# A change to a kernel

A Trainium2 kernel in Tile. Each change is traced through the code before it is run; then its result is given, and at the end why.

## The inputs

From the reference program:

~~~python
D_MODEL = 1024
BATCH = 1
SEQ = 512
DEPTH = 1
D_HEAD = 64
NSA_HEADS = 8
NSA_KV_HEADS = 2
NSA_GROUP = NSA_HEADS // NSA_KV_HEADS
D_NSA = NSA_HEADS * D_HEAD
D_KV = NSA_KV_HEADS * D_HEAD
N_BRANCH = 3
N_GATES = NSA_HEADS * N_BRANCH
CMP_BLOCK = 32
CMP_STRIDE = 16
CMP_HIDDEN = 256
SEL_BLOCK = 64
SEL_TOPK = 16
WINDOW = 512
Q_BLOCK = 64
GMLP_GROUPS = 8
GMLP_GROUP_DIM = 64
D_GMLP = GMLP_GROUPS * GMLP_GROUP_DIM
CHUNK = 128
D_MIX = D_NSA + D_GMLP
D_PROJ = D_NSA + 6 * D_KV + N_GATES + 2 * D_GMLP
SPLITS = (D_NSA, D_NSA + D_KV, D_NSA + 2 * D_KV, D_NSA + 3 * D_KV, D_NSA + 4 * D_KV, D_NSA + 5 * D_KV, D_NSA + 6 * D_KV, D_NSA + 6 * D_KV + N_GATES)
REL_BUCKETS = 32
REL_MAX_DIST = 128
D_FF = 2816
CONV_WIDTH = 3
EPS = 1e-6
NEG_INF = -1e30
FORCED_SCORE = 1e4
_first_inputs = first_inputs
_narrow_inputs = first_inputs
DEPTH_2 = 2
CHUNK_2 = 64
Q_BLOCK_2 = 128
ROPE_THETA = 10000.0
RMS_EPS = 1e-6
A_HEADS = D_MODEL // 128
A_HEAD_DIM = 64
IDX_HEADS = 8
def setup_inputs(seed=0):
    out = dict(first_inputs(seed))
    for name, value in second_inputs(seed + 1).items():
        if name != "x":
            out[name + "_2"] = value
    for name, value in third_inputs(seed + 2).items():
        if name != "x":
            out[name + "_3"] = value
    return out
def setup_inputs(seed=0):
    import zlib
    import numpy as np
    out = dict(_drawn_inputs(seed))
    spreads = {}
    factors = {'cmp_b1_k': 3.767, 'k_norm_cmp': 2.838}
    for name, (base, spread) in spreads.items():
        noise = np.random.default_rng([zlib.crc32(name.encode()), seed]).standard_normal(out[name].shape)
        drawn = base * np.exp(spread * noise) if base else spread * noise
        out[name] = jnp.asarray(drawn.astype(out[name].dtype))
    for name, factor in factors.items():
        out[name] = (out[name] * factor).astype(out[name].dtype)
    return out
~~~

## The kernel

This version passes the check below. Parts that the changes do not touch are left out, as marked.

~~~python
import math
from collections import deque
from contextlib import ExitStack
from functools import partial
import numpy as np
import concourse.bacc as bacc
import concourse.bass as bass
import concourse.tile as tile
from concourse import mybir
from concourse.bass_utils import run_bass_kernel_spmd
F32 = mybir.dt.float32
F32R = mybir.dt.float32r
# ... lines 13 to 17 left out
P = 128
T = 512
KT = 8
NT = 4
# ... lines 22 to 49 left out
def prep(i):
# ... lines 51 to 72 left out
    kc, vc, ks, vs, kw, vw = (w[:, 512 + 128 * j : 640 + 128 * j] for j in range(6))
# ... lines 74 to 99 left out
    for s in "kv":
        d.add("pe" + s, np.tile(i["cmp_pe_" + s][0].T, (2, 1)))
# ... lines 102 to 109 left out
    sb = np.repeat(i["sgu_b"][0].reshape(4, 2, 1, P), 64, axis=2).transpose(1, 2, 0, 3).reshape(P, 512)
    a["b1_sgub"] = np.ascontiguousarray(sb)
    a["b1_c"], a["b1_d"], a["b1_e"] = c.array(), d.array(), e.array()
    for l in range(2):
        w = i["w_in_2"][l]
        qa, ka, va, iq, ik, iw, qb, kb, vb = np.split(w, np.cumsum([512, 512, 512, 256, 32, 8, 512, 512])[:8], axis=1)
        n = f"b2{l}_"
        a[n + "win"] = kpieces(np.concatenate([iq, ik, ik, ik, ik, qa, ka, qb, kb], 1))
        a[n + "wtA"] = kmajor(np.concatenate([iw, va[:, :256]], 1))
        a[n + "wtB"] = kmajor(va[:, 256:])
        a[n + "wtC"] = np.concatenate([kmajor(vb[:, :256]), kmajor(vb[:, 256:])], 1)
        a[n + "wout"] = kpieces(i["w_out_2"][l])
# ... lines 122 to 134 left out
    for dim in (64, 32):
        inv = np.float32(10000.0) ** (-np.arange(0, dim, 2, dtype=np.float32) / np.float32(dim))
        ang = (np.arange(T, dtype=np.float32)[:, None] * inv[None, :]).T
# ... lines 138 to 140 left out
    cm = np.zeros((P, T), np.float32)
# ... lines 142 to 144 left out
    z, xbc, dt, qkv, gz, ga, gb, gs, gg = np.split(
# ... lines 146 to 168 left out
class Build:
    def __init__(self, tc, aps, offs, ctx):
        self.tc, self.nc, self.aps, self.offs = tc, tc.nc, aps, offs
        self.ctx = ctx
# ... lines 173 to 179 stand in the diff
    def t(self, shape, tag=None, bufs=None, dt=F32, name="t"):
        nm = self.n(name)
        return self.sb.tile(shape, dt, name=nm, tag=tag or nm, bufs=bufs or 1)
    def make_slots(self, n):
        self.slots = deque(range(n))
        self.rings = {}
        self.owned = {}
    def t512(self, dt=F32, name="t"):
        k = self.slots.popleft()
        v = self.t([P, T], tag=f"slot{k}", dt=dt, name=name)
        self.owned[id(v)] = (v, k)
        return v
    def free(self, *items):
        for it in items:
            if isinstance(it, (list, tuple)):
                self.free(*it)
            elif it is not None:
                self.slots.append(self.owned.pop(id(it))[1])
    def tmp(self, dt=F32, name="tmp"):
        return self.t([P, T], tag="tmp", bufs=self.TMP, dt=dt, name=name)
    def set_ring(self, **kinds):
        for kind, n in kinds.items():
            self.slots.extend(self.rings.pop(kind, ()))
            if n:
                self.rings[kind] = deque(self.slots.popleft() for _ in range(n))
    def r512(self, kind, dt=F32):
        ring = self.rings[kind]
        ring.rotate(-1)
        return self.t([P, T], tag=f"slot{ring[-1]}", dt=dt, name=kind)
    def small(self, n, dt=F32, name="sm"):
        return self.t([P, n], tag=f"small{n}", bufs=8 if n <= 8 else 2, dt=dt, name=name)
    def banks(self, **kinds):
        self.bank = {k: deque(v) for k, v in kinds.items()}
    def pst(self, kind="mm", name="p"):
        ring = self.bank[kind]
        ring.rotate(-1)
        return self.ps.tile([P, T], F32, name=self.n(name), tag=f"bank{ring[-1]}", bufs=1)
# ... lines 217 to 220 left out
    def load_pack(self, name, shared=None):
        ap = self.aps[name]
        if shared is not None:
            shared.append(self.t512(name="pack"))
# ... lines 225 to 229 left out
    def load_piece(self, ap):
        nc = self.nc
        n = ap.shape[1]
        raw = self.t([P, 1024], tag="wraw", bufs=self.WR, name="wraw")[:, :n]
        nc.sync.dma_start(raw, ap)
        hi, lo = (self.t([P, 1024], tag=tg, bufs=self.WS, dt=F32R, name=tg)[:, :n] for tg in ("whi", "wlo"))
        nc.scalar.copy(hi, raw)
        nc.vector.tensor_tensor(lo, raw, hi.bitcast(F32), op=ALU.subtract)
        return hi, lo
    def split(self, src, name="s", tiles=None):
        hi = self.t512(F32R, name + "h") if tiles is None else tiles[0]
        lo = self.t512(F32R, name + "l") if tiles is None else tiles[1]
        self.nc.scalar.copy(hi, src)
# ... lines 243 to 279 stand in the diff
    def scores(self, q, k, qt, masks, mx, sm):
        nc = self.nc
        n = P * (qt + 1)
        out = [self.pst("s", "s") for _ in range(2)]
# ... lines 284 to 290 stand in the diff
            nc.vector.tensor_tensor_reduce(
                t[:, :n], out[g][:, :n], masks[g], 1.0, 3e38, op0=ALU.add, op1=ALU.min, accum_out=mx[:, g : g + 1]
            )
            nc.scalar.activation(
                t[:, :n], t[:, :n], AF.Exp, bias=mx[:, g : g + 1], scale=-1.0, accum_out=sm[:, g : g + 1]
            )
            tb.append(t)
        return tb
    def turned(self, t, qt):
        nc = self.nc
        n = P * (qt + 1)
# ... lines 302 to 308 stand in the diff
    def rsqrt(self, y, v):
        nc = self.nc
        n = v.shape[-1]
        ti = self.t([P, n], tag=f"rsi{n}", bufs=2, dt=I32, name="rsi")
# ... lines 313 to 315 left out
        for _ in range(3):
            nc.vector.scalar_tensor_tensor(u, v, -0.5, y, op0=ALU.mult, op1=ALU.mult)
            nc.vector.tensor_tensor(u, u, y, op=ALU.mult)
            nc.vector.scalar_tensor_tensor(y, u, 1.5, y, op0=ALU.add, op1=ALU.mult)
# ... lines 320 to 326 stand in the diff
        self.nc.vector.tensor_copy(e, cols.unsqueeze(3).to_broadcast([P, NT, 2, 64]))
        return self.bcast_cols(lambda tt: e[:, tt].rearrange("p h d -> p (h d)"), tag)
    def stat(self, scale=None, ways=1):
        return {"acc": [], "n": 0, "scale": scale, "ways": ways}
    def stat_add(self, st, k, src):
        nc = self.nc
        scale = 1.0 if st["scale"] is None else st["scale"][:, k : k + 1]
        accs, i = st["acc"], st["n"] % st["ways"]
        if len(accs) <= i:
            accs.append(self.t512(name="sqacc"))
            nc.scalar.activation(accs[i], src, AF.Square, scale=scale)
        else:
            sq = self.tmp(name="sq")
            nc.scalar.activation(sq, src, AF.Square, scale=scale)
            eng = nc.vector if i else nc.gpsimd
            eng.tensor_tensor(accs[i], accs[i], sq, op=ALU.add)
        st["n"] += 1
    def col_sums(self, *accs):
# ... lines 345 to 351 stand in the diff
        return ps[:, :NT]
    def stat_end(self, st):
        v = self.small(4)
        self.nc.vector.tensor_scalar(v, self.col_sums(*st["acc"]), 1.0 / 1024, EPS, op0=ALU.mult, op1=ALU.add)
        self.free(st["acc"])
        r = self.t([P, NT], tag="rcol", bufs=4, name="rcol")
        self.rsqrt(r, v)
        return r
    def bcast_row(self, r):
        pb = self.bcast_cols(lambda tt: r[:, tt : tt + 1].to_broadcast([P, P]))
# ... lines 362 to 364 left out
    def norm_in(self, x, g, hi, lo):
        self.nc.scalar.activation(hi, x, AF.Copy, scale=g)
        self.nc.vector.scalar_tensor_tensor(lo, x, g, hi.bitcast(F32), op0=ALU.mult, op1=ALU.subtract)
    def xg_tiles(self):
        return [(self.t512(F32R, "xh"), self.t512(F32R, "xl")) for _ in range(KT)]
    def block1(self, x, B, first, g_next, stats):
        nc, C = self.nc, self.C
        self.banks(mm=(0, 1, 2), at=(3, 4), hd=(5,), rel=(6,), qss=(7,))
        self.set_ring(cmp=4)
        win, wtok, wv = self.aps["b1_win"], self.aps["b1_wtok"], self.aps["b1_wv"]
        st = self.stat(ways=2)
        xg = self.xg_tiles()
        for k in range(KT):
            self.norm_in(x[k], B["g_attn"][:, k : k + 1], *xg[k])
        second = self.load_piece(win[1])
        for k in range(KT):
# ... lines 381 to 384 left out
        rcol = self.stat_end(st)
        rbc = self.bcast_row(rcol)
        def proj(m, piece=None):
            ps = self.lin_T(win[m], xg, piece=piece)
# ... lines 389 to 391 left out
        qk, pss = [], self.pst("qss", "qss")
        def proj_qk(m):
            qk.append(proj(2 + m))
            sq = self.tmp(name="qsq")
            nc.scalar.activation(sq, qk[m], AF.Square)
            for tt in range(NT):
                nc.tensor.matmul(
                    pss[:, tt * 12 + 2 * m : tt * 12 + 2 * m + 2], sq[:, tt * P : (tt + 1) * P], C["blk2"],
                    start=True, stop=True,
                )
        def windows(src, s):
            pe = D["pe" + s]
            j2 = lambda ap: ap.rearrange("p (j n) -> p j n", j=8)
            blk = [j2(self.r512("cmp")) for _ in range(2)]
# ... lines 406 to 414 left out
            return [self.split(b.rearrange("p j n -> p (j n)"), "blk") for b in blk]
        hts = []
        def hidden(blk, s):
            ps = self.pst("hd", "hid")
            w1 = self.aps["b1_cw1" + s]
            for c in range(4):
                w = self.load_piece(w1[:, c * 1024 : (c + 1) * 1024])
                for j in range(4):
                    jj = c * 4 + j
                    b = [p[:, jj % 8 * 64 : jj % 8 * 64 + 64] for p in blk[jj // 8]]
                    self.mm3(ps[:64, :256], b, [p[:, j * 256 : (j + 1) * 256] for p in w], jj == 0, jj == 15)
# ... lines 426 to 429 left out
            pt = self.pst("hd", "hT")
            for j in range(2):
                nc.tensor.transpose(pt[:, j * 64 : (j + 1) * 64], h2[:, j * P : (j + 1) * P], C["ident"][:64, :64])
# ... lines 433 to 444 left out
        ps = self.pst("hd", "kcmp")
# ... lines 446 to 451 left out
        ps = self.pst("hd", "kcss")
# ... lines 453 to 458 left out
        ps = self.pst("hd", "kcb")
        nc.tensor.matmul(ps[:, :64], rk[:64].to_broadcast([64, P]), C["ident"][:64, :64], start=True, stop=True)
# ... lines 461 to 527 left out
        qs, ks = [], []
# ... lines 529 to 535 left out
        self.banks(mm=(0, 1, 2), at=(3, 4), hd=(5,), rel=(6, 7))
        for qt in range(NT):
            nv = 8 * qt + 7
            for g in range(2):
                ps = self.pst("rel", "sc")
                hs, ts, ns = slice(64 * g, 64 * g + 64), slice(qt * P, (qt + 1) * P), slice(32 * g, 32 * g + nv + 1)
# ... lines 542 to 547 left out
                mx = self.small(4)
# ... lines 549 to 554 left out
                sm = self.small(4)
                for r in range(4):
                    nc.scalar.activation(
                        pc[:, r, :nv], pc[:, r, :nv], AF.Exp, bias=mx[:, r : r + 1], scale=-1.0,
                        accum_out=sm[:, r : r + 1],
# ... lines 560 to 568 left out
                pt = self.pst("hd", "pcT")
                nc.tensor.transpose(pt[:, :P], pc.rearrange("p r n -> p (r n)"), C["ident"])
# ... lines 571 to 573 left out
        ss, g2 = self.small(4), []
# ... lines 575 to 587 left out
        for tt in range(NT):
# ... lines 589 to 623 left out
        mix = [None] * KT
        self.banks(mm=(0, 1), s=(2, 3, 4), tr=(5, 6), o=(7,), at=(2, 3, 4))
        self.set_ring(cmp=0, stile=6, pts=6)
        for r in range(4):
            O = self.pst("o", "O")
            for g in range(2):
                nc.tensor.matmul(O[64 * g : 64 * g + 64], vpad[:, g, r], pcT[g], start=True, stop=False)
            for br in range(2):
                for qt in range(NT):
                    N = P * (qt + 1)
                    mx, sm, f = self.small(2), self.small(2), self.small(2)
                    tb = self.scores(
                        qs[r], ks[br], qt, [strip[4 * g + r][:, 384 - P * qt :] for g in range(2)], mx, sm
                    )
                    nc.vector.reciprocal(f, sm)
                    gsel = gate[:, qt].rearrange("p (g r b) -> p g r b", g=2, b=3)[:, :, r, 1 + br]
                    nc.vector.tensor_tensor(f, f, gsel, op=ALU.mult)
                    pts = []
                    for g in range(2):
                        nc.vector.tensor_scalar(tb[g][:, :N], tb[g][:, :N], f[:, g : g + 1], None, op0=ALU.mult)
                        pts.append(self.turned(tb[g], qt))
                    for kt in range(qt + 1):
                        for g in range(2):
                            nc.tensor.matmul(
                                O[64 * g : 64 * g + 64, qt * P : N],
                                vtok[kt][:, br * P + 64 * g : br * P + 64 * g + 64], pts[g][:, kt * P : (kt + 1) * P],
                                start=False, stop=br == 1 and qt == 3 and kt == 3,
                            )
            self.free(qs[r], strip[r], strip[4 + r])
            mix[r] = self.split(O, "o")
# ... lines 654 to 657 left out
            else:
                ms = ((0, 1, 2), (3, 4, 5), (6, 7))[r - 1]
                self.out_proj(x, self.aps["b1_wout"][:, :, 512:], mix[4:], None, [], ms)
        self.free(ks, pcT, vtk, vps, mix[4:])
        self.set_ring(stile=0, pts=0)
        mix = mix[:4]
        st = self.stat()
        hg = self.out_proj(x, self.aps["b1_wout"][:, :, :512], mix, B["g_ffn"], [st])
        self.free(mix)
# ... lines 667 to 669 left out
        def ff(f):
            cv = []
            for h in range(2):
# ... lines 673 to 676 left out
                o = self.tmp(name="cv")
                nc.scalar.activation(
                    o, up, AF.Identity, scale=cw(2), bias=B["conv_b"][:, 2 * f + h : 2 * f + h + 1]
                )
                for j in (1, 2):
                    late = o[:, j:]
                    nc.vector.scalar_tensor_tensor(late, up[:, : T - j], cw(2 - j), late, op0=ALU.mult, op1=ALU.add)
                cv.append(o)
            nc.scalar.activation(cv[1], cv[1], AF.Silu)
            nc.vector.tensor_tensor(cv[0], cv[0], cv[1], op=ALU.mult)
            return self.split(cv[0], "act")
# ... lines 688 to 690 left out
    def rope(self, ps, dim, cs, sn):
        nc = self.nc
        o, t = (self.r512("rope") for _ in range(2))
        nc.scalar.copy(o, ps)
        for p in range(0, P, dim):
            for a, b in ((p, p + dim // 2), (p + dim // 2, p)):
                nc.scalar.dma_start(t[a : a + dim // 2], o[b : b + dim // 2])
        nc.gpsimd.tensor_tensor(o, o, cs, op=ALU.mult)
        nc.vector.tensor_tensor(t, t, sn, op=ALU.mult)
        nc.gpsimd.tensor_tensor(o, o, t, op=ALU.add)
        return o
# ... lines 702 to 708 stand in the diff
        rbc = self.bcast_row(rcol)
        def table(name):
            t = self.t512(name="tab")
            nc.sync.dma_start(t, self.aps[name])
            nc.vector.tensor_tensor(t, t, rbc, op=ALU.mult)
            return t
# ... lines 715 to 722 stand in the diff
            nc.vector.tensor_scalar(
# ... lines 724 to 731 stand in the diff
            nc.vector.match_replace(sc, m8, sc, -3e38)
        for qt in range(1, NT):
            N = P * (qt + 1)
            sc = self.t512(name="isc")
            msl.append(sc)
# ... lines 737 to 743 stand in the diff
                else:
                    r = self.tmp(name="relu")
                    nc.scalar.activation(r[:, :N], ps[:, :N], AF.Relu)
                    nc.vector.scalar_tensor_tensor(sc[:, :N], r[:, :N], w, sc[:, :N], op0=ALU.mult, op1=ALU.add)
            nc.gpsimd.memset(sc[:64, N - 64 : N], -BIG)
            masks.append(sc[:, :N])
            top += [partial(top8, sc[:, :N]) for _ in range(16)]
            top.append(
# ... lines 752 to 762 stand in the diff
                A["wtC"][:, c * 2048 : (c + 1) * 2048], 256, xg,
                lambda tt, ps: nc.scalar.activation(
                    vB[tt][:, c * 256 : (c + 1) * 256], ps, AF.Copy, scale=rcol[:, tt : tt + 1]
                ),
            )
        lam_init = 0.8 - 0.6 * math.exp(-0.3 * l)
        lp = self.tmp(name="lam")
        nc.sync.dma_start(lp[:, :256], self.aps[f"b2{l}_lam"])
        nc.vector.tensor_tensor(lp[:, :128], lp[:, :128], lp[:, 128:256], op=ALU.mult)
        ls, nlam = self.small(2), self.t([P, 1], tag="nlam", bufs=2, name="nlam")
        nc.vector.tensor_reduce(ls, lp[:, :128].rearrange("p (a d) -> p a d", a=2), axis=AX.X, op=ALU.add)
        le = self.small(2)
        nc.scalar.activation(le, ls, AF.Exp)
# ... lines 776 to 864 stand in the diff
        st2 = self.stat()
        hg = self.out_proj(x, A["wout"][:, :, :512], mix, G[f"g_ffn{l}"], [st2])
        self.free(mix)
        rbc2 = self.bcast_row(self.stat_end(st2))
        return self.ffn(x, lambda f: self.swiglu(A["wup"], f, hg, rbc2), A["wdn"], hg, rbc2, g_next, stats)
    def conv4(self, m, ps, rbc, Q, out):
        nc = self.nc
        up = self.r512("cv")
        nc.vector.tensor_tensor(up, ps, rbc, op=ALU.mult)
        cw = lambda j: Q["cw"][:, 4 * m + j : 4 * m + j + 1]
        nc.scalar.activation(out, up, AF.Copy, scale=cw(3))
        for j in (1, 2, 3):
            late = out[:, j:]
            nc.vector.scalar_tensor_tensor(late, up[:, : T - j], cw(3 - j), late, op0=ALU.mult, op1=ALU.add)
# ... lines 879 to 883 left out
    def block3(self, x, xg, rcol, Q, g_next, stats):
        nc, C = self.nc, self.C
        mm = nc.tensor.matmul
        win = self.aps["b3_win"]
        c4 = lambda ap: ap.rearrange("p (c i) -> p c i", c=NT)
        ts = lambda tt: slice(tt * P, (tt + 1) * P)
        per_head = lambda ap, h: ap[:, :, h].unsqueeze(2).to_broadcast([P, NT, P])
        self.banks(mm=(0, 1), at=(2, 3), kk=(4, 5), ss=(6,), lv=(7,))
        self.set_ring(row=3, cv=3)
        rows = self.tc.dram_tile([56, T], F32, name="rows")
        rbc = self.bcast_row(rcol)
        def spread(r, c0=0):
            t = self.r512("row")
            full = rows[:, :]
            nc.sync.dma_start(t[:, c0:], bass.AP(full.tensor, full.offset + r * T + c0, [[0, P], [1, T - c0]]))
            return t
        def to_rows(cols, n, r0):
            ps = self.pst("at", "rows")
            for tt in range(NT):
                nc.tensor.transpose(ps[:n, ts(tt)], cols[:, tt], C["ident"])
            t = self.tmp(name="rowt")[:n]
            nc.scalar.copy(t, ps[:n])
            nc.sync.dma_start(rows[r0 : r0 + n, :], t)
        ps = self.pst("at")
        wh, wl = self.load_piece(self.aps["b3_wsm"])
        for k in range(KT):
            s = slice(k * 32, (k + 1) * 32)
            self.mm3(ps[:32], (wh[:, s], wl[:, s]), xg[k], k == 0, k == KT - 1)
        raw = self.tmp(name="sv")[:32]
        nc.scalar.copy(raw, ps[:32])
        ps = self.pst("at", "svT")
        for tt in range(NT):
            nc.tensor.transpose(ps[:, tt * 32 : tt * 32 + 32], raw[:, ts(tt)], C["ident"][:32, :32])
        as_cols = lambda t, n: t[:, : NT * n].rearrange("p (t c) -> p t c", t=NT)
        csl = [self.t512(name="cols") for _ in range(2)]
# ... lines 919 to 921 left out
        v, y, zz, z2 = (as_cols(self.tmp(name="sv"), n) for n in (32, 24, 24, 24))
        nc.vector.tensor_tensor(
            v, as_cols(ps, 32), rcol.unsqueeze(2).to_broadcast([P, NT, 32]), op=ALU.mult
        )
        nc.scalar.activation(betac, v[:, :, 24:], AF.Tanh, scale=0.5)
        nc.vector.tensor_scalar(betac, betac, 0.5, 0.5, op0=ALU.mult, op1=ALU.add)
        ea = self.small(24)
        nc.scalar.activation(ea, Q["alog"], AF.Exp)
        v = v[:, :, :24]
        all4 = lambda ap: ap.unsqueeze(1).to_broadcast([P, NT, 24])
        nc.vector.tensor_tensor(v, v, all4(Q["dtb"]), op=ALU.add)
        nc.scalar.activation(y, v, AF.Abs)
        nc.scalar.activation(y, y, AF.Exp, scale=-1.0)
        nc.vector.tensor_scalar(zz, y, 2.0, None, op0=ALU.add)
        nc.vector.reciprocal(zz, zz)
# ... lines 937 to 948 left out
        ps = self.pst("at", "cum")
# ... lines 950 to 956 left out
        ps = self.pst("at", "last")
        mm(cols(ps), C["ident"][:, 127:128].to_broadcast([P, P]), cum2, start=True, stop=True)
        nc.vector.tensor_tensor(eend, cols(ps), cumc, op=ALU.subtract)
# ... lines 960 to 977 left out
        AT, pss = {}, self.pst("ss", "kss")
        for h in range(8):
            k = self.conv4(8 + h, self.lin_T(win[8 + h], xg), rbc, Q, self.t512(name="k"))
            nc.sync.dma_start(dK[h], k)
            sq = self.tmp(name="ksq")
# ... lines 983 to 1043 left out
        def levels(h):
            Th, TTh = half_T[h]
            T3, TT3, A3 = c4(Th), c4(TTh), c4(AT[h])
            xs = self.tmp(name="xlev")
# ... lines 1048 to 1099 left out
        self.banks(mm=(0, 1), at=(2,), tr=(3,), o=(4, 6), yo=(5, 7))
# ... lines 1101 to 1117 left out
        for g in range(2):
            Bg, Cg = BC[g], BC[2 + g]
            xs = xsg[4 * g : 4 * g + 4]
            pt = self.pst("tr", "Bt")
            for tt in range(NT):
                nc.tensor.transpose(pt[:, ts(tt)], Bg[:, ts(tt)], C["ident"])
# ... lines 1124 to 1132 left out
            for tt in range(NT):
                pt = self.pst("tr", "xt")
                for m in range(4):
                    nc.tensor.transpose(pt[:, m * P : (m + 1) * P], xs[m][:, ts(tt)], C["ident"])
# ... lines 1137 to 1195 left out
        self.banks(mm=(0, 1), at=(4,), tr=(2, 3), pv=(5, 6), lv=(5, 6), o=(7,))
# ... lines 1197 to 1205 left out
        def delta(h, q, vt, zt):
            TT3 = c4(TT[h])
            kn, em, ge = self.t512(name="kn"), self.t512(name="em"), spread(40 + h, P)
            nc.sync.dma_start(kn, dK[h])
            nc.sync.dma_start(em, dE[h])
            pt = self.pst("tr", "vt")
            for tt in range(NT):
                nc.tensor.transpose(pt[:, ts(tt)], vt[:, ts(tt)], C["ident"])
            vb, kbe, kd = vt, self.t512(name="kbe"), self.t512(name="kd")
            nc.vector.tensor_tensor(c4(vb), c4(pt), per_head(vbs, h), op=ALU.mult)
            pt = self.pst("tr", "kt")
            for tt in range(NT):
                nc.tensor.transpose(pt[:, ts(tt)], kn[:, ts(tt)], C["ident"])
# ... lines 1219 to 1223 left out
            qk = em
            nc.vector.tensor_tensor(qk, ps, em, op=ALU.mult)
            sq = self.tmp(name="qsq")
# ... lines 1227 to 1235 left out
            O = self.pst("o", "O")
            S, ss = None, self.small(4)
            for tt in range(NT):
# ... lines 1239 to 1246 left out
                if tt < 3:
# ... lines 1248 to 1256 left out
                    S = S2
# ... lines 1258 to 1262 left out
            oT = self.tmp(name="oT")
            nc.vector.tensor_tensor(c4(oT), c4(O), r.unsqueeze(2).to_broadcast([P, NT, P]), op=ALU.mult)
            pt = self.pst("tr", "oT")
            for tt in range(NT):
                nc.tensor.transpose(pt[:, ts(tt)], oT[:, ts(tt)], C["ident"])
# ... lines 1268 to 1277 left out
        for m in range(KT):
# ... lines 1279 to 1285 left out
        for h in range(8):
# ... lines 1287 to 1289 left out
            if h >= 3:
                gates.append(gate(60 + len(gates)))
        while len(gates) < 8:
            gates.append(gate(60 + len(gates)))
        self.set_ring(row=0, cv=0)
        mg = []
        for m in range(KT):
# ... lines 1297 to 1299 left out
            pt = self.tmp(name="part")
            nc.sync.dma_start(pt, dP[m])
            nc.gpsimd.tensor_tensor(t, t, pt, op=ALU.add)
            mg.append(self.scaled(t, 0.5, "mg"))
        self.free(yg, xg, rbc, gates, csl)
        st2 = self.stat()
        hg = self.out_proj(x, self.aps["b3_wout"], mg, Q["g_ffn"], [st2])
# ... lines 1307 to 1311 left out
    def swiglu(self, w, f, hg, rbc):
        nc = self.nc
        pg = self.lin_T(w[2 * f], hg)
        g = self.tmp(name="g")
# ... lines 1316 to 1320 left out
        return self.split(g, "act")
    def ffn(self, x, ff, wdn, hg, rbc, g_next, stats):
        h = FF // 2
        act = [ff(f) for f in range(h)]
        self.out_proj(x, wdn[:, :, : h * P], act, None, [])
# ... lines 1326 to 1328 left out
        r = self.out_proj(x, wdn[:, :, h * P :], act, g_next, stats)
        self.free(act)
        return r
    def out_proj(self, x, w, xs, g, stats, ms=range(KT)):
        nc = self.nc
        hg = []
        for m in ms:
            ps = self.lin_T(w[m], xs)
            nc.vector.tensor_tensor(x[m], x[m], ps, op=ALU.add)
            if g is not None:
                t = (self.t512(F32R, "xh"), self.t512(F32R, "xl"))
                self.norm_in(x[m], g[:, m : m + 1], *t)
                hg.append(t)
            for st in stats:
                self.stat_add(st, m, x[m])
        return hg
    def gelu2(self, x, out):
        nc = self.nc
        nc.scalar.activation(out, x, AF.Square)
        nc.vector.scalar_tensor_tensor(out, out, 1.0 / 0.044715, x, op0=ALU.add, op1=ALU.mult)
# ... lines 1349 to 1357 stand in the diff
        b.TMP, b.WR, b.WS = 4, 4, 3
        b.banks(mm=(0, 1), at=(2, 3, 4), s=(2, 3, 4), tr=(5, 6), o=(7,))
        nc = tc.nc
        b.make_slots(NS)
        x = [b.t([P, T], name=f"x{k}") for k in range(KT)]
        if stage in (1, 3):
            B = b.load_pack("b1_c")
            first = b.load_piece(aps["b1_win"][0])
            for k in range(KT):
                nc.sync.dma_start(x[k], aps["xT"][:, k])
            b.C, G, Q = (b.load_pack(n) for n in ("cst", "b2_c", "b3_c"))
            st = b.stat()
            xg = b.block1(x, B, first, G["g_mix0"], [st])
        else:
            b.C, G, Q = (b.load_pack(n) for n in ("cst", "b2_c", "b3_c"))
            for k in range(KT):
                nc.sync.dma_start(x[k], aps["xT"][:, k])
        if stage == 2:
            st = b.stat()
            xg = b.xg_tiles()
            for k in range(KT):
                b.norm_in(x[k], G["g_mix0"][:, k : k + 1], *xg[k])
                b.stat_add(st, k, x[k])
        if stage in (2, 3):
            st1 = b.stat()
            xg = b.block2(0, x, xg, st, G, G["g_mix1"], [st1])
            st2 = b.stat()
            gfm = b.t([P, KT], name="gfm")
            nc.vector.tensor_tensor(gfm, G["g_final"], Q["g_mix"], op=ALU.mult)
            st3 = b.stat(G["g_final"])
            xg = b.block2(1, x, xg, st1, G, gfm, [st2, st3])
            r1 = b.stat_end(st2)
            v, r2 = b.small(4), b.small(4)
# ... lines 1391 to 1397 left out
            for k in range(KT):
                nc.vector.scalar_tensor_tensor(x[k], x[k], G["g_final"][:, k : k + 1], rbc, op0=ALU.mult, op1=ALU.mult)
            b.free(rbc)
        if stage in (3, 4):
            if stage == 4:
                st = b.stat()
                xg = b.xg_tiles()
                for k in range(KT):
                    b.norm_in(x[k], Q["g_mix"][:, k : k + 1], *xg[k])
# ... lines 1407 to 1409 left out
            b.block3(x, xg, r2, Q, None, [st])
            rbc = b.bcast_row(b.stat_end(st))
            for k in range(KT):
                nc.vector.scalar_tensor_tensor(x[k], x[k], Q["g_out"][:, k : k + 1], rbc, op0=ALU.mult, op1=ALU.mult)
        for k in range(KT):
            nc.sync.dma_start(out[:, k], x[k])
def kernel(**inputs):
    arrays, offs = prep(inputs)
    nc = bacc.Bacc("TRN2", target_bir_lowering=False, num_devices=1)
    aps, feed = {}, {}
    for name, a in arrays.items():
        feed["in_" + name] = a
        aps[name] = nc.dram_tensor("in_" + name, a.shape, mybir.dt.from_np(a.dtype), kind="ExternalInput").ap()
    out = nc.dram_tensor("out_y", (P, KT, T), F32, kind="ExternalOutput").ap()
    with tile.TileContext(nc) as tc:
        build(tc, aps, offs, out)
    r = run_bass_kernel_spmd(nc, [feed], core_ids=[0])
    y = np.asarray(r.results[0]["out_y"])
    return np.ascontiguousarray(y.transpose(2, 1, 0).reshape(1, T, KT * P))
~~~

## The check

Each version is built for the chip and then run in the instruction-level simulator with its race detector on. The run must end, and the outputs must be finite and agree with the reference within bounds. A version can fail by a data race, a semaphore race, a deadlock, NaN or inf, wrong values, a read of memory that it has not written, or a refusal by the build. The simulator fills memory that was never written with NaN and refuses most reads of bytes that still belong to an earlier tile. Tile gives a tile its slot at its first write; tiles of one tag take their slots in the order in which the code first writes them, while other ready work may be reordered; a deadlock over slots is found when the kernel is built. The race detector takes semaphore waits and drains, with what follows from them, as order. Queue order serves between TensorE's matmuls and transposes, except in the row-tile case below; on another engine it does not order a compute instruction's write after an earlier compute instruction's read, whatever the distance. It also counts as data races, when nothing orders them, two engines on one PSUM bank and 32-partition quadrant, reads included; two matmuls from different row tiles of one tiling mode into one bank and quadrant; and two Pool instructions in which different Q7 cores both read or both write the same 16 partitions, the cores being counted from each operand's start partition. A wait on an engine's compute instruction covers its earlier compute instructions. Most reads of SBUF or PSUM bytes last written under another tensor's name are refused, padding included.

## Change 1, to the kernel above

~~~diff
--- before.py
+++ after.py
@@ -173,7 +173,13 @@
         self.uid = 0
         self.sb = ctx.enter_context(tc.tile_pool(name="sb", bufs=1))
         self.ps = ctx.enter_context(tc.tile_pool(name="ps", bufs=1, space=PSUM))
-        self.nsplit = 0
+        self.pinned = False
+    def pe(self, ins):
+        return self.tc.keep_in_program_order(ins) if self.pinned else ins
+    def mm(self, *a, **k):
+        self.pe(self.nc.tensor.matmul(*a, **k))
+    def tp(self, *a):
+        self.pe(self.nc.tensor.transpose(*a))
     def n(self, s):
         self.uid += 1
         return f"{s}_{self.uid}"
@@ -243,37 +249,50 @@
         self.nc.vector.tensor_tensor(lo, src, hi.bitcast(F32), op=ALU.subtract)
         return hi, lo
     def lin_T(self, ap, xs, tag="mm", piece=None):
+        return last_of(self.lin_steps(ap, xs, tag, piece))
+    def lin_steps(self, ap, xs, tag="mm", piece=None):
         nk = len(xs)
-        out = self.pst(tag)
+        out = None
         k = 0
         while k < nk:
             c = min(8, nk - k)
             wh, wl = piece or self.load_piece(ap[:, k * P : (k + c) * P])
+            out = out or self.pst(tag)
             for j in range(c):
                 s = slice(j * P, (j + 1) * P)
                 self.mm3(out, (wh[:, s], wl[:, s]), xs[k + j], k + j == 0, k + j == nk - 1)
+                yield out
             k += c
-        return out
-    def lin_tok(self, ap, n, xs, done):
+    def lin_tok(self, *args):
+        last_of(self.tok_steps(*args))
+    def tok_steps(self, ap, n, xs, done, wide=1):
         c = 1024 // n
-        pieces = [self.load_piece(ap[:, k * n : min(k + c, KT) * n]) for k in range(0, KT, c)]
-        mm = self.nc.tensor.matmul
-        for tt in range(NT):
-            ps = self.pst("mm")[:, :n]
-            ts = slice(tt * P, (tt + 1) * P)
-            for k in range(KT):
-                wh, wl = pieces[k // c]
-                s = slice((k % c) * n, (k % c + 1) * n)
-                mm(ps, xs[k][0][:, ts], wh[:, s], start=k == 0, stop=False)
-                mm(ps, xs[k][0][:, ts], wl[:, s], start=False, stop=False)
-                mm(ps, xs[k][1][:, ts], wh[:, s], start=False, stop=k == KT - 1)
-            done(tt, ps)
+        mm = self.mm
+        for t0 in range(0, NT, wide):
+            pss = [self.pst("mm")[:, :n] for _ in range(wide)]
+            for k0 in range(0, KT, c):
+                kn = min(c, KT - k0)
+                if t0 == 0:
+                    pieces = [] if k0 == 0 else pieces
+                    pieces.append(self.load_piece(ap[:, k0 * n : (k0 + kn) * n]))
+                wh, wl = pieces[k0 // c]
+                for tt, ps in enumerate(pss, t0):
+                    ts = slice(tt * P, (tt + 1) * P)
+                    for k in range(k0, k0 + kn):
+                        s = slice((k - k0) * n, (k - k0 + 1) * n)
+                        mm(ps, xs[k][0][:, ts], wh[:, s], start=k == 0, stop=False)
+                        mm(ps, xs[k][0][:, ts], wl[:, s], start=False, stop=False)
+                        mm(ps, xs[k][1][:, ts], wh[:, s], start=False, stop=k == KT - 1)
+                        if k % 2:
+                            yield
+            for tt, ps in enumerate(pss, t0):
+                done(tt, ps)
     def scaled(self, o, scale, name):
         t = self.t512(F32R, name + "h"), self.t512(F32R, name + "l")
         self.norm_in(o, scale, *t)
         return t
     def mm3(self, out, w, x, start=True, stop=True):
-        mm = self.nc.tensor.matmul
+        mm = self.mm
         mm(out, w[0], x[0], start=start, stop=False)
         mm(out, w[0], x[1], start=False, stop=False)
         mm(out, w[1], x[0], start=False, stop=stop)
@@ -284,7 +303,7 @@
         for c, (i, j) in enumerate(((0, 0), (0, 1), (1, 0))):
             for g in range(2):
                 hs = slice(64 * g, 64 * g + 64)
-                nc.tensor.matmul(out[g][:, :n], q[i][hs, qt * P : n], k[j][hs, :n], start=c == 0, stop=c == 2)
+                self.mm(out[g][:, :n], q[i][hs, qt * P : n], k[j][hs, :n], start=c == 0, stop=c == 2)
         tb = []
         for g in range(2):
             t = self.r512("stile")
@@ -302,7 +321,7 @@
         pt = self.pst("tr", "tr")
         for kt in range(qt + 1):
             ks = slice(kt * P, (kt + 1) * P)
-            nc.tensor.transpose(pt[:, ks], t[:, ks], self.C["ident"])
+            self.tp(pt[:, ks], t[:, ks], self.C["ident"])
         o = self.r512("pts")
         nc.scalar.copy(o[:, :n], pt[:, :n])
         return o
@@ -320,7 +339,7 @@
     def bcast_cols(self, col_of_tt, tag="at"):
         ps = self.pst(tag, "bc")
         for tt in range(NT):
-            self.nc.tensor.matmul(ps[:, tt * P : (tt + 1) * P], col_of_tt(tt), self.C["ident"], start=True, stop=True)
+            self.mm(ps[:, tt * P : (tt + 1) * P], col_of_tt(tt), self.C["ident"], start=True, stop=True)
         return ps
     def bcast_pairs(self, cols, tag="at"):
         e = self.tmp(name="bexp").rearrange("p (t h d) -> p t h d", t=NT, h=2)
@@ -345,7 +364,7 @@
         ps = self.pst("at", "ss")
         for tt in range(NT):
             for i, a in enumerate(accs):
-                self.nc.tensor.matmul(
+                self.mm(
                     ps[:, tt : tt + 1], a[:, tt * P : (tt + 1) * P], self.C["ones"],
                     start=i == 0, stop=i == len(accs) - 1,
                 )
@@ -702,7 +721,7 @@
     def block2(self, l, x, xg, st, G, g_next, stats):
         nc, C = self.nc, self.C
         A = {k: self.aps[f"b2{l}_{k}"] for k in ("win", "wtA", "wtB", "wtC", "wout", "wup", "wdn")}
-        self.banks(mm=(0, 1), s=(2, 3, 4), tr=(5,), o=(6, 7), at=(7,))
+        self.banks(mm=(0, 1, 5, 6), s=(2, 3, 4), at=(7,))
         self.set_ring(stile=6, pts=4, rope=4)
         cmask = self.load_t512("b2_cmask")
         rcol = self.stat_end(st)
@@ -715,8 +734,11 @@
         ci, si, cs, sn = (table(n) for n in ("b2_cos32", "b2_sin32", "b2_cos64", "b2_sin64"))
         self.free(rbc)
         rotated = lambda m, dim, c, s: self.rope(self.lin_T(A["win"][m], xg), dim, c, s)
-        idx = [self.split(rotated(m, 32, ci, si), "idx") for m in range(3)]
+        idx = [self.split(rotated(m, 32, ci, si), "idx") for m in (2, 0, 1)]
         self.free(ci, si)
+        heads = lambda q, k: (
+            self.scaled(rotated(q, 64, cs, sn), -0.125, "q"), self.split(rotated(k, 64, cs, sn), "k")
+        )
         vA = [self.t512(name="vA") for _ in range(NT)]
         iw = self.t([P, NT, 8], tag="iw", bufs=2, name="iw")
         def doneA(tt, ps):
@@ -724,8 +746,10 @@
                 iw[:, tt], ps[:, :8], rcol[:, tt : tt + 1], 1.0 / 16, op0=ALU.mult, op1=ALU.mult
             )
             nc.scalar.activation(vA[tt][:, :256], ps[:, 8:264], AF.Copy, scale=rcol[:, tt : tt + 1])
-        self.lin_tok(A["wtA"], 264, xg, doneA)
-        masks, msl, top, last = [cmask[:, 384:]], [], [], [None]
+        self.lin_tok(A["wtA"], 264, xg, doneA, 4)
+        order = [(11, 15), (12, 16), (13, 17), (14, 18), (3, 7), (4, 8), (5, 9), (6, 10)]
+        qk = {0: heads(*order[0])}
+        masks, msl, top = [cmask[:, 384:]], [], []
         def top8(sc):
             m8 = self.t([P, 8], tag="m8", bufs=4, name="m8")
             nc.vector.max(m8, sc)
@@ -737,7 +761,7 @@
             for h in range(8):
                 hs = slice(32 * (h % 4), 32 * (h % 4) + 32)
                 ps = self.pst("s", "is")
-                self.mm3(ps[:, :N], [p[hs, qt * P : N] for p in idx[h // 4]], [p[hs, :N] for p in idx[2]])
+                self.mm3(ps[:, :N], [p[hs, qt * P : N] for p in idx[1 + h // 4]], [p[hs, :N] for p in idx[0]])
                 w = iw[:, qt, h : h + 1]
                 if h == 0:
                     nc.vector.tensor_scalar(sc[:, :N], ps[:, :N], 0.0, w, op0=ALU.max, op1=ALU.mult)
@@ -752,11 +776,7 @@
                 partial(nc.vector.tensor_scalar, sc[:, :N], sc[:, :N], -2e38, BIG, op0=ALU.is_gt, op1=ALU.mult)
             )
         self.free(idx)
-        heads = lambda q, k: (
-            self.scaled(rotated(q, 64, cs, sn), -0.125, "q"), self.split(rotated(k, 64, cs, sn), "k")
-        )
         mix = [None] * KT
-        qk = [heads(11, 15)]
         vB = [self.t512(name="vB") for _ in range(NT)]
         for c in range(2):
             self.lin_tok(
@@ -776,89 +796,131 @@
         nc.vector.scalar_tensor_tensor(nlam, le[:, 1:2], -lam_init, le[:, :1], op0=ALU.add, op1=ALU.subtract)
         gsub = self.t([P, 1], tag="gsub", bufs=2, name="gsub")
         nc.vector.tensor_scalar(gsub, G[f"g_sub{l}"], 1.0 - lam_init, None, op0=ALU.mult)
-        def attend_diff(h, q, k):
-            O = self.pst("o", "O")
-            s0, ss = self.small(4), self.small(4)
-            sq = self.tmp(name="osq")
-            for qt in range(NT):
-                N, ts = P * (qt + 1), slice(qt * P, (qt + 1) * P)
-                mx, sm, f = self.small(2), self.small(2), self.small(1)
-                tb = self.scores(q, k, qt, [cmask[:, T - N :]] * 2, mx, sm)
-                nc.vector.reciprocal(f, sm[:, 1:2])
-                nc.vector.scalar_tensor_tensor(f, f, nlam, sm[:, :1], op0=ALU.mult, op1=ALU.mult)
-                last[0] = nc.vector.scalar_tensor_tensor(
-                    tb[0][:, :N], tb[1][:, :N], f, tb[0][:, :N], op0=ALU.mult, op1=ALU.add
+        self.banks(mm=(0, 1), s=(2, 3, 4), tr=(5,), o=(6, 7), at=(7,))
+        state, tails, at = {}, [], [0]
+        def diff_scores(u, qt):
+            N = P * (qt + 1)
+            if qt == 0:
+                state[u] = self.small(4), self.small(4), self.tmp(name="osq")
+            mx, sm, f = self.small(2), self.small(2), self.small(1)
+            tb = self.scores(*qk[u], qt, [cmask[:, T - N :]] * 2, mx, sm)
+            nc.vector.reciprocal(f, sm[:, 1:2])
+            nc.vector.scalar_tensor_tensor(f, f, nlam, sm[:, :1], op0=ALU.mult, op1=ALU.mult)
+            nc.vector.scalar_tensor_tensor(tb[0][:, :N], tb[1][:, :N], f, tb[0][:, :N], op0=ALU.mult, op1=ALU.add)
+            nc.gpsimd.tensor_copy(state[u][0][:, qt : qt + 1], sm[:, :1])
+            return tb[:1]
+        def diff_values(u, qt, pts):
+            if qt == 0:
+                O[u] = self.pst("o", "O")
+            s0, ss, sq = state[u]
+            ts = slice(qt * P, (qt + 1) * P)
+            for kt in range(qt + 1):
+                self.mm(
+                    O[u][:, ts], pts[0][:, kt * P : (kt + 1) * P], vB[kt][:, u * P : (u + 1) * P],
+                    start=kt == 0, stop=kt == qt,
                 )
-                nc.gpsimd.tensor_copy(s0[:, qt : qt + 1], sm[:, :1])
-                pts = self.turned(tb[0], qt)
-                for kt in range(qt + 1):
-                    nc.tensor.matmul(
-                        O[:, ts], pts[:, kt * P : (kt + 1) * P], vB[kt][:, h * P : (h + 1) * P], start=kt == 0, stop=kt == qt
-                    )
-                nc.scalar.activation(sq[:, ts], O[:, ts], AF.Square, accum_out=ss[:, qt : qt + 1])
-            self.free(q, k)
+            nc.scalar.activation(sq[:, ts], O[u][:, ts], AF.Square, accum_out=ss[:, qt : qt + 1])
+            if qt < 3:
+                return
             v, r = self.small(4), self.small(4)
             nc.vector.scalar_tensor_tensor(v, s0, EPS, s0, op0=ALU.mult, op1=ALU.mult)
             nc.vector.scalar_tensor_tensor(v, ss, 1.0 / 128, v, op0=ALU.mult, op1=ALU.add)
             self.rsqrt(r, v)
             c4 = lambda ap: ap.rearrange("p (c i) -> p c i", c=NT)
             ob = self.tmp(name="ob")
-            nc.vector.tensor_tensor(c4(ob), c4(O), r.unsqueeze(2).to_broadcast([P, NT, P]), op=ALU.mult)
-            pt = self.pst("tr", "oT")
-            for qt in range(NT):
-                ts = slice(qt * P, (qt + 1) * P)
-                nc.tensor.transpose(pt[:, ts], ob[:, ts], C["ident"])
-            mix[4 + h] = self.scaled(pt, gsub, "o")
-        def attend_sparse(m, q, k, O, qts):
-            for qt in qts:
-                N = P * (qt + 1)
-                mx, sm, f = self.small(2), self.small(2), self.small(2)
-                tb = self.scores(q, k, qt, [masks[qt]] * 2, mx, sm)
-                nc.vector.reciprocal(f, sm)
-                pts = []
+            nc.vector.tensor_tensor(c4(ob), c4(O[u]), r.unsqueeze(2).to_broadcast([P, NT, P]), op=ALU.mult)
+            def tail():
+                pt = self.pst("tr", "oT")
+                for qt in range(NT):
+                    ts = slice(qt * P, (qt + 1) * P)
+                    self.tp(pt[:, ts], ob[:, ts], C["ident"])
+                mix[4 + u] = self.scaled(pt, gsub, "o")
+            tails.append((at[0] + TA, tail))
+        def sparse_scores(u, qt):
+            N = P * (qt + 1)
+            mx, sm, f = self.small(2), self.small(2), self.small(2)
+            tb = self.scores(*qk[u], qt, [masks[qt]] * 2, mx, sm)
+            nc.vector.reciprocal(f, sm)
+            for g in range(2):
+                nc.vector.tensor_scalar(tb[g][:, :N], tb[g][:, :N], f[:, g : g + 1], None, op0=ALU.mult)
+            return tb
+        def sparse_values(u, qt, pts):
+            m = u - 4
+            if qt == 0:
+                O[u] = self.pst("o", "O")
+            for kt in range(qt + 1):
                 for g in range(2):
-                    nc.vector.tensor_scalar(tb[g][:, :N], tb[g][:, :N], f[:, g : g + 1], None, op0=ALU.mult)
-                    pts.append(self.turned(tb[g], qt))
-                for kt in range(qt + 1):
-                    for g in range(2):
-                        nc.tensor.matmul(
-                            O[64 * g : 64 * g + 64, qt * P : N], vA[kt][:, (2 * m + g) * 64 : (2 * m + g + 1) * 64],
-                            pts[g][:, kt * P : (kt + 1) * P], start=kt == 0, stop=kt == qt,
-                        )
+                    self.mm(
+                        O[u][64 * g : 64 * g + 64, qt * P : (qt + 1) * P],
+                        vA[kt][:, (2 * m + g) * 64 : (2 * m + g + 1) * 64],
+                        pts[g][:, kt * P : (kt + 1) * P], start=kt == 0, stop=kt == qt,
+                    )
             if qt == 3:
-                self.free(q, k)
-                mix[m] = self.split(O, "o")
-        order = [(11, 15), (12, 16), (13, 17), (14, 18), (3, 7), (4, 8), (5, 9), (6, 10)]
-        out_a = lambda ms: self.out_proj(x, A["wout"][:, :, 512:], mix[4:], None, [], ms)
-        for u in range(8):
-            if u < 7:
-                qk.append(heads(*order[u + 1]))
-            if u == 6:
-                self.free(xg, cs, sn)
-            if u < 4:
-                attend_diff(u, *qk[u])
-                if u == 0:
-                    for f in top[:34]:
-                        f()
-                elif u == 3:
-                    with self.tc.issue_after(last[0].ins):
-                        for f in top[34:]:
-                            f()
-            elif u == 5:
-                Os = [self.pst("o", "O") for _ in range(2)]
-                for qts in (range(3), [3]):
-                    for m in range(2):
-                        attend_sparse(m, *qk[4 + m], Os[m], qts)
-            elif u > 5:
-                attend_sparse(u - 4, *qk[u], self.pst("o", "O"), range(NT))
-            if u == 3:
+                mix[m] = self.split(O[u], "o")
+        def heads_steps(u):
+            qk[u] = []
+            for i, m in enumerate(order[u]):
+                for j, ps in enumerate(self.lin_steps(A["win"][m], xg)):
+                    if j == KT - 1:
+                        o = self.rope(ps, 64, cs, sn)
+                        qk[u].append(self.split(o, "k") if i else self.scaled(o, -0.125, "q"))
+                    yield
+        def filling():
+            for u in (1, 2, 4, 5, 3, 6, 7):
+                if u == FB:
+                    yield from self.tok_steps(
+                        A["wtB"], 256, xg,
+                        lambda tt, ps: nc.scalar.activation(vA[tt][:, 256:], ps, AF.Copy, scale=rcol[:, tt : tt + 1]),
+                    )
+                yield from heads_steps(u)
+            self.free(xg, cs, sn)
+            for m in range(KT):
+                for j, ps in enumerate(self.lin_steps(A["wout"][m][:, 512:], mix[4:])):
+                    if j == 3:
+                        nc.vector.tensor_tensor(x[m], x[m], ps, op=ALU.add)
+                    yield
+        fill = filling()
+        done_f = [0]
+        def feed(n):
+            for _ in range(n):
+                if done_f[0] >= 128 and None in mix[4:]:
+                    return
+                if next(fill, 0) != 0:
+                    done_f[0] += 1
+        plan = [tuple(map(int, p)) for p in PLAN.split()]
+        O, tbs = {}, {}
+        def scores(j):
+            if j < len(plan):
+                u, qt = plan[j]
+                while u not in qk or len(qk[u]) < 2:
+                    feed(1)
+                tbs[j] = (diff_scores if u < 4 else sparse_scores)(u, qt)
+                if qt == 3:
+                    self.free(qk[u])
+        self.pinned = True
+        for j in range(LA):
+            scores(j)
+        feed(F0)
+        for j, (u, qt) in enumerate(plan):
+            want = F0 + (j + 1) * (160 - F0) // len(plan) - done_f[0]
+            scores(j + LA)
+            for f in top[TC[j] : TC[j + 1]]:
+                f()
+            feed(want // 3)
+            pts = []
+            for t in tbs.pop(j):
+                pts.append(self.turned(t, qt))
+                feed(want // 3)
+            at[0] = j
+            while tails and tails[0][0] <= j:
+                tails.pop(0)[1]()
+            feed(F0 + (j + 1) * (160 - F0) // len(plan) - done_f[0])
+            (diff_values if u < 4 else sparse_values)(u, qt, pts)
+            if (u, qt) == (3, 3):
                 self.free(vB)
-                self.lin_tok(
-                    A["wtB"], 256, xg,
-                    lambda tt, ps: nc.scalar.activation(vA[tt][:, 256:], ps, AF.Copy, scale=rcol[:, tt : tt + 1]),
-                )
-            if u >= 5:
-                out_a(((), (0, 1, 2), (3, 4, 5), (6, 7))[u - 4])
+        for _ in fill:
+            pass
+        self.pinned = False
         self.free(vA, msl, cmask, mix[4:])
         self.set_ring(stile=0, pts=0, rope=0)
         mix = mix[:4]
@@ -1349,9 +1411,16 @@
         nc.scalar.activation(out, out, AF.Tanh, scale=0.044715 * GELU_C)
         nc.vector.scalar_tensor_tensor(out, out, 1.0, x, op0=ALU.add, op1=ALU.mult)
         return out
+def last_of(steps):
+    for r in steps:
+        pass
+    return r
 def bass_strided(ap, dims):
     return bass.AP(ap.tensor, ap.offset, [list(ap.ap[0])] + [list(d) for d in dims])
 NS = 66
+PLAN = "00 01 02 03 10 11 12 13 20 21 22 23 40 41 42 50 51 52 30 31 32 33 43 53 60 61 62 63 70 71 72 73"
+TC = [min(51, 2 * j + j // 3) for j in range(33)]
+FB, F0, LA, TA, T0 = 6, 16, 2, 3, 3
 def build(tc, aps, offs, out, stage=3, x0=None):
     with ExitStack() as ctx:
         b = Build(tc, aps, offs, ctx)
~~~

### Trace

1. The hunks, in order.
 - `__init__`: `nsplit` becomes `pinned`; `pe`, `mm`, `tp` wrap TensorE instructions with `keep_in_program_order`.
 - `lin_T`/`lin_tok` now run the generators `lin_steps`/`tok_steps` through `last_of`. `lin_steps` takes its bank after the weight load; `tok_steps` may be 4 banks wide.
 - `scores`, `turned`, `bcast_cols`, `col_sums` use the wrappers.
 - block2 opens with `banks(mm=(0, 1, 5, 6), s=(2, 3, 4), at=(7,))`; the index splits are ordered 2, 0, 1.
 - `lin_tok(wtA, ..., 4)`; `heads(*order[0])` moves ahead of the index scores.
 - The attention loop is replaced: `banks(mm=(0, 1), s=(2, 3, 4), tr=(5,), o=(6, 7), at=(7,))`, closures, `filling`, `feed`, a plan of 32 items, `top` paced by `TC`.
 - Constants `PLAN`, `TC`, `FB, F0, LA, TA, T0` and `last_of` are added.

2. Generators. Does `last_of` return the right tile? `lin_steps` yields `out` after each k, and the last yield is the same tile. For 11 k-tiles the loop runs c=8 then c=3, and `out = out or self.pst(tag)` keeps one bank. `tok_steps` for wtA has n=264, c=3, pieces of 3, 3, 2 k-tiles, so at most three `whi`/`wlo` tiles are live and WS is 3. Four accumulators take banks 0, 1, 5, 6, one group per bank, so no `start` flag clears another group's bits. This fits.

3. Index order. `idx` now holds m=2, 0, 1. The matmul reads `idx[1 + h // 4]` as q (m=0 or 1) and `idx[0]` as k (m=2). The old code read `idx[h // 4]` and `idx[2]`. These are the same operands.

4. Count of fill steps. Each head unit gives 2×8=16 steps, and seven units give 112. wtB has n=256, c=4, NT=4 and a yield on each odd k, so 4×4=16. That makes 128. Out-projection: 8×4=32. The total is 160, as the constants 128 and 160 say. Every item yields None, and `None != 0` counts it.

5. Slots of the 66. Held in the loop: xg 16, rings 6+4+4=14, cmask 1, cs and sn 2, vA 4, masks 3, vB 4, which is 44. After item j, 16+(j+1)·4.5 fill steps are done: unit 1 is complete at 16 steps, 2 at 32, 4 at 48, 5 at 64, 3 at 80, wtB at 96, 6 at 112, 7 at 128. At j=17, units 4, 5 and 3 hold 12 and mix holds 6: 62. At j=19 qk[3] is freed before unit 6 has its first half. The deque does not run empty.

6. Rings. `stile` has 6 and two items of look-ahead: items j, j+1, j+2 hold 6 tiles, and the pair reused by j+2 was last read by `turned` of j-1, already emitted. `pts` has 4: a diff item takes one, a sparse item two. Tags tmp (4) and small4 (8): a diff unit holds osq and ob, and s0, ss, v, r; the delayed tail lags three items. These hold.

7. Output banks. The plan is indexed: u0 at 0–3, u1 at 4–7, u2 at 8–11, 40 41 42 at 12–14, 50 51 52 at 15–17, u3 at 18–21, 43 at 22, 53 at 23, u6 at 24–27, u7 at 28–31. Can two banks serve units 4, 5 and 3? `O[u] = self.pst("o", "O")` runs at qt 0. The deque (6, 7) is rotated by -1 and its last entry taken: O0 gets 6, O1 gets 7, O2 gets 6, O4 (item 12) gets 7, O5 (item 15) gets 6, O3 (item 18) gets 7.
 O4 is still open at item 18: its quarter qt=3 is written at item 22, and `mix[m] = self.split(O[u], "o")` reads it only then. O3 has tag `bank7` with `bufs=1`, so its first write at item 18 needs the release of O4, which depends on all accessors of O4, item 22 included.

8. Could reordering save it? Under `self.pinned = True` the TensorE instructions are kept in program order: the item-18 value matmul stands ahead of the item-22 matmuls, yet waits for them. That is a cycle.
 Does it hold without the pin, in case the builder method does less than its name? Take `pts`. Items 18, 19, 20, 21 write one `pts` tile each, all four ring slots. Item 22 writes two more, in the slots of items 18 and 19. Those are released only when `diff_values(3, 0)` and `(3, 1)` have read them, and these matmuls write O3, which waits for O4, which waits for item 22's values, which need item 22's `pts`. The cycle closes again through tags whose first writes are in code order.

9. Is O3's bank perhaps another? The `banks` call just before `state, tails, at` makes a fresh deque, and only `diff_values` and `sparse_values` ask for kind "o". `at=(7,)` has no user in the loop. Step 7 stands.

10. Mask pacing, the other place. `masks[qt]` is the index tile updated in place by `top`: 17 entries per qt, 51 in all. Item 14 is (4, 2), its scores are emitted at iteration 12 before that iteration's slice, so TC[12]=24+4=28 entries are out, and mask 2 needs 34. Item 22 is (4, 3), emitted at iteration 20 with TC[20]=40+6=46 of 51; item 23 at iteration 21 has 49. Item 13 (4, 1) has TC[11]=25 against 17, which is enough, and item 17 has TC[15]=35 against 34. So three score items would read masks half extracted and not yet turned into 0/BIG. The values would be finite but wrong, were the kernel to run.

11. Weighing. The mask fault would show only in a completed run. The bank cycle exists on every schedule and appears when slots are assigned, while the kernel is built: O3 in bank 7 waits for O4, whose last writes sit behind O3. The forecast is a deadlock found by the build, with wrong values behind it.

Verdict before the run: it deadlocks (chance of passing: 2 in 100).

### Result

The version deadlocked.

~~~text
DeadlockException: Deadlock detected!
Tile whi_1896_8651 (needed by I-8653, InstTensorCopy from kernel.py::242) is waiting for a slot of tag 'whi' of pool 'sb' (bufs=3); all of that tag's slots are held by whi_1800_8274, whi_1831_8391, whi_1861_8509.
Tile wraw_1967_8919 (needed by I-8920, InstDMACopy from kernel.py::240) is waiting for a slot of tag 'wraw' of pool 'sb' (bufs=4); all of that tag's slots are held by wraw_1895_8649, wraw_1929_8773, wraw_1937_8803, wraw_1952_8859.
Tile O_1814_8331 (needed by I-8332, InstMatmult from kernel.py::180) is waiting for a slot of tag 'bank7' of pool 'ps' (bufs=1); all of that tag's slots are held by O_1711_7904.
If the tiles on a line above must be live at the same time, raise bufs= for their tag or give some of them another tag.
  line 1493, in kernel: with tile.TileContext(nc) as tc:
~~~

## Trying a fix

Steps 7 and 8 found it: O_1814_8331, needed by I-8332, is O3 waiting for 'bank7', held by O_1711_7904, O4. The whi_1896_8651 and wraw_1967_8919 waits are fill loads behind it. Repair: finish unit 3 before unit 4 in PLAN and filling; raise TC for step 10's masks.

~~~diff
--- before.py
+++ after.py
@@ -867,5 +867,5 @@
                     yield
         def filling():
-            for u in (1, 2, 4, 5, 3, 6, 7):
+            for u in range(1, 8):
                 if u == FB:
                     yield from self.tok_steps(
@@ -1419,6 +1419,6 @@
     return bass.AP(ap.tensor, ap.offset, [list(ap.ap[0])] + [list(d) for d in dims])
 NS = 66
-PLAN = "00 01 02 03 10 11 12 13 20 21 22 23 40 41 42 50 51 52 30 31 32 33 43 53 60 61 62 63 70 71 72 73"
-TC = [min(51, 2 * j + j // 3) for j in range(33)]
+PLAN = "00 01 02 03 10 11 12 13 20 21 22 23 30 31 32 33 40 41 42 50 51 52 43 53 60 61 62 63 70 71 72 73"
+TC = [min(51, 13 * j // 5) for j in range(33)]
 FB, F0, LA, TA, T0 = 6, 16, 2, 3, 3
 def build(tc, aps, offs, out, stage=3, x0=None):
~~~

Only units 4 and 5 now overlap, in banks 6 and 7; every reuse follows a finished output. Item 18 finds TC[16]=41 entries against 34, and item 22 finds TC[20]=51. The slot count peaks near 60 of 66. Units 3 to 7 are filled before their scores. The remaining risk is a second fault in left-out lines or the pinned fill, hidden by the first deadlock. Chance of passing: 82 in 100.

The patched version passed the check.

The run confirms that the changed order builds and passes the check; the patched version was not run on a chip. The patch cures the fault. It gives up the overlap of unit 3 with the open units 4 and 5. No run tested the fill order or the `TC` line alone, so no run shows that either is needed. The message does not name the units of `O_1814` and `O_1711`; the code does. Line 180 is the wrapper `mm`, which of the users of an `O` tile only the loop of `block2` calls, and in its ring for bank 7 (units 1, 4, 3, 7) only unit 3 asks for the bank while the unit before it, unit 4, is still open.

## Why change 1 failed

The rule, a tile waits until its tag's slot is released, is stated in the message. With two output banks, at most two units may be open.

Before the change, each `attend_diff` call finished its output before the next began, and at `u == 5` units 4 and 5 opened both banks with no third unit between their first and last quarters. All of `top` was emitted by `u == 3`, ahead of every sparse score.

On a chip. The build stops while the instructions are being ordered, so no program exists and nothing reaches a chip.

The trace in hindsight. Step 7 decided it, with step 8 closing the cycle through pinned order and, independently, through `pts`. Both hold, and so do the counts of 160 fill steps and 44 held slots.

The message settles bank 7 as the contended tag. Step 8's first argument leaned on the name `keep_in_program_order`, whose body is not printed; its second did not need it.

Step 10's second fault was never run alone, because the build stopped first. Its counts hold: TC[12]=28 against 34, TC[20]=46 and TC[21]=49 against 51. The patched version lacks it by the same count.

To carry over. When a plan interleaves units that each hold an accumulator bank from first to last item, list for every item which units are open, and check that a new unit's bank in the ring was closed by an earlier item. Check likewise that paced side work is emitted before the item that reads its result.
